# A change to a kernel

A Trainium2 kernel in Tile. Each change is traced through the code before it is run; then its result is given, and at the end why.

## The inputs

From the reference program:

~~~python
D_MODEL = 2048
BATCH = 1
SEQ = 256
DEPTH = 1
CHUNK = 64
PLE_DIM = 256
EPS = 1e-6
ATT_HEAD_DIM = 64
ATT_WIDTH = D_MODEL // 2
ATT_HEADS = ATT_WIDTH // ATT_HEAD_DIM
BAND_CHUNKS = 9
MAX_REL_DIST = 256
GLA_HEADS = 4
GLA_WIDTH = D_MODEL // 2
GLA_DV = GLA_WIDTH // GLA_HEADS
GLA_KEY_WIDTH = GLA_WIDTH // 2
GLA_DK = GLA_KEY_WIDTH // GLA_HEADS
GLA_GATE_RANK = 16
GLA_GATE_TAU = 16.0
MIX_WIDTH = ATT_WIDTH + GLA_WIDTH
IN_SPLITS = (ATT_WIDTH, ATT_WIDTH, ATT_WIDTH,
             GLA_KEY_WIDTH, GLA_KEY_WIDTH,
             GLA_WIDTH, GLA_WIDTH,
             GLA_GATE_RANK)
IN_PROJ_WIDTH = sum(IN_SPLITS)
D_FF = 5632
CONV_WIDTH = 3
HEAD_DIM = 128
ATTN_HEADS = 8
RET_HEADS = 8
ATTN_WIDTH = ATTN_HEADS * HEAD_DIM
RET_WIDTH = RET_HEADS * HEAD_DIM
MIX_WIDTH_2 = ATTN_WIDTH + RET_WIDTH
IN_COLS = 3 * ATTN_WIDTH + 4 * RET_WIDTH
D_FF_2 = -(-(8 * D_MODEL) // (3 * 256)) * 256
MOBA_BLOCK = 256
MOBA_TOPK = 3
MOBA_Q_CHUNK = 32
RET_CHUNK = 128
RMS_EPS = 1e-6
def setup_inputs(seed=0):
    out = dict(first_inputs(seed))
    for name, value in second_inputs(seed + 1).items():
        if name != "x":
            out[name + "_2"] = value
    return out
def setup_inputs(seed=0):
    import zlib
    import numpy as np
    out = dict(_drawn_inputs(seed))
    spreads = {}
    factors = {'b_ffn_conv': 3.295,
     'norm_ple_w': 5.771,
     'q_norm_2': 8.0,
     'k_norm_2': 8.0,
     'g_ret_2': 2.937,
     'g_ple_2': 22.1,
     'b_ple_gate_2': 200.0}
    for name, (base, spread) in spreads.items():
        noise = np.random.default_rng([zlib.crc32(name.encode()), seed]).standard_normal(out[name].shape)
        drawn = base * np.exp(spread * noise) if base else spread * noise
        out[name] = __import__('jax').numpy.asarray(drawn.astype(out[name].dtype))
    for name, factor in factors.items():
        out[name] = (out[name] * factor).astype(out[name].dtype)
    return out
~~~

## The kernel

This version passes the check below. Parts that the changes do not touch are left out, as marked.

~~~python
import numpy as np
import concourse.bass as bass
from concourse import mybir
F32 = mybir.dt.float32
F32R = mybir.dt.float32r
I32 = mybir.dt.int32
AF = mybir.ActivationFunctionType
ALU = mybir.AluOpType
PSUM = bass.MemoryType.PSUM
P = 128
T = 256
D = 2048
KT = D // P
FF = 5632
EPS = 1e-6
FMIN = float(np.finfo(np.float32).min)
NEG = -1e30
MIX_ORDER = (0, 1, 2, 3, 8, 9, 10, 11, 4, 5, 6, 7, 12, 13, 14, 15)
HALVES = ((0, 24), (24, 44))
def weight_plan():
    tiles = []
    full = tuple(range(KT))
    def gemm(n, kts, chunks):
        for ch in chunks:
            for i in range(0, len(kts), n):
                tiles.append((kts[i : i + n], ch))
    def even(name, lo, hi, step):
        return [[(name, c, c + step)] for c in range(lo, hi, step)]
    def wide(name, lo, hi):
        gemm(2, full, even(name, lo, hi, 512))
    def narrow(name, lo, hi, kts=full):
        gemm(4, kts, even(name, lo, hi, 256))
    def ffn(gate, up, off, down):
        for a, b in HALVES:
            gemm(4, full, [[(gate, c * P, c * P + P), (up, off + c * P, off + c * P + P)] for c in range(a, b)])
            narrow(down, 0, D, tuple(range(a, b)))
    def ple(gate, proj):
        for c in range(0, D, 512):
            narrow(gate, c, c + 512)
            gemm(2, (0, 1), even(proj, c, c + 512, 512))
# ... lines 41 to 55 left out
def plan_offsets(tiles):
    out, off = [], 0
    for kts, ch in tiles:
        f = len(kts) * sum(b - a for _, a, b in ch)
        out.append((off, f))
        off += P * f
    return out, off
VEC = [
# ... lines 64 to 68 left out
VOFF = {}
# ... lines 70 to 73 left out
NV = _o
class Net:
    LOADS = 7
    HI = 4
    LO = 3
    def __init__(self, nc, tc, pools, ins, out):
        self.nc, self.tc = nc, tc
        self.sp, self.wp, self.ps = pools
        self.ins, self.out = ins, out
        self.plan = weight_plan()
        self.offs, _ = plan_offsets(self.plan)
        self.i = 0
        self.raw, self.H, self.L = {}, {}, {}
        self.ev, self.side = [], []
        self.done = set()
        self.nacc = 0
        self.forced = []
    def t(self, tag, shape, dt=F32, bufs=1, name=None):
        return self.sp.tile(shape, dt, tag=tag, name=name or tag, bufs=bufs)
    def psum(self, tag, bufs):
        return self.ps.tile([P, 512], F32, tag=tag, name=tag, bufs=bufs)
    def acc(self):
        return self.ps.tile([P, 2, 512], F32, tag="acc", name="acc", bufs=2)
    def sc(self):
        return self.psum("sc", 2)
    def tr(self):
        return self.psum("tr", 1)
    def pv(self):
        return self.psum("pv", 1)
    def cut(self, i, part):
        f = self.offs[i][1]
        return slice(0, f) if part is None else slice(part * f // 2, (part + 1) * f // 2)
    def load(self, i, part=None):
        if i >= len(self.plan):
            return
        off, f = self.offs[i]
        if part in (None, 0):
            self.raw[i] = self.wp.tile([P, 1024], F32, tag="raw", name="raw", bufs=4)
        src = self.ins["weights"][off : off + P * f].rearrange("(p f) -> p f", p=P)
        a = self.cut(i, part)
        self.nc.sync.dma_start(self.raw[i][:, a], src[:, a])
    def split_hi(self, i, part=None):
        if i >= len(self.plan):
            return
        if part in (None, 0):
            self.H[i] = self.wp.tile([P, 1024], F32R, tag="wh", name="wh", bufs=5)
        a = self.cut(i, part)
        self.nc.scalar.activation(self.H[i][:, a], self.raw[i][:, a], AF.Copy)
    def split_lo(self, i, part=None):
        if i >= len(self.plan):
            return
        if part in (None, 0):
            self.L[i] = self.wp.tile([P, 1024], F32R, tag="wl", name="wl", bufs=4)
        a = self.cut(i, part)
        r = self.raw[i]
        if part in (None, 1):
            del self.raw[i]
        self.nc.vector.tensor_sub(self.L[i][:, a], r[:, a], self.H[i][:, a].bitcast(F32))
    def slot(self, nk):
        i = self.i
        self.i += 1
        self.split_hi(i + self.HI)
        self.split_lo(i + self.LO)
        self.load(i + self.LOADS)
        self.tick()
        assert len(self.plan[i][0]) == nk
        return self.H.pop(i), self.L.pop(i), self.offs[i][1] // nk
    def step(self, q, g):
        try:
            next(g)
        except StopIteration:
            q.remove(g)
    def tick(self):
        for g in self.ev[:2]:
            self.step(self.ev, g)
        if self.side:
            self.step(self.side, self.side[0])
    def need(self, key):
        n = 0
        while key not in self.done:
            n += 1
            assert n < 10000 and (self.ev or self.side), key
            self.tick()
        if n:
            self.forced.append((self.i, key, n))
    def freeing(self, c, g):
        for v in g:
            if v:
                self.done.add(("acc", c))
            else:
                yield
        self.done.add(("acc", c))
    def wait(self, key):
        while key not in self.done:
            yield
    def begin_chunk(self):
        c = self.nacc
        self.nacc += 1
        if c >= 2:
            self.need(("acc", c - 2))
        return c, self.acc()
    def mm(self, out, lhsT, rhs, start, stop, **kw):
        self.nc.tensor.matmul(out, lhsT, rhs, start=start, stop=stop, skip_group_check=True, **kw)
    def need_acts(self, acts):
        for a in acts:
            if a[1] is not None:
                self.need(a[1])
    def prod_p(self, acts, outs, apart):
        H, L, w = self.slot(2)
        for b, o in enumerate(outs):
            for k, (x, _) in enumerate(acts):
                sl = slice(k * w + b * P, k * w + b * P + P)
                self.mm(o, H[:, sl], x[:, :T], k == 0 and (apart or b % 2 == 0), False)
                self.mm(o, H[:, sl], x[:, T:], False, False)
                self.mm(o, L[:, sl], x[:, :T], False, k == 1)
    def prod_b(self, acts, acc):
        nk = len(acts)
        for g in range(0, nk, 4):
            self.need_acts(acts[g : g + 4])
            H, L, w = self.slot(4)
            assert w == 256
            for j in range(4):
                x, _ = acts[g + j]
                for b in range(2):
                    sl = slice(j * w + b * P, j * w + b * P + P)
                    self.mm(acc[:, b, :], H[:, sl], x, g + j == 0, False)
                    self.mm(acc[:, b, T:], L[:, sl], x[:, :T], False, g + j == nk - 1)
    def prod_a(self, acts, acc):
        nk = len(acts)
        for g in range(0, nk, 2):
            self.need_acts(acts[g : g + 2])
            H, L, w = self.slot(2)
            for j in range(2):
                x, _ = acts[g + j]
                for t in range(2):
# ... lines 209 to 214 left out
                    self.mm(o, x[:, ls], H[:, sl], False, g + j == nk - 1)
    def join(self, acc, dst):
        m = self.v2(self.t("tq", [P, 512], bufs=2))
        self.nc.scalar.activation(m, acc[:, :, T:], AF.Copy)
        yield
        self.nc.vector.tensor_add(dst, m, acc[:, :, :T])
    def chunk(self, kind, acts, evict):
        c, acc = self.begin_chunk()
        (self.prod_a if kind == "A" else self.prod_b)(acts, acc)
        self.ev.append(self.freeing(c, evict(acc)))
    def v2(self, ap):
        return ap.rearrange("p (b t) -> p b t", b=2)
    def bc2(self, ap):
        return ap.unsqueeze(1).broadcast_to([P, 2, ap.shape[-1]])
    def col(self, name, j):
        o = VOFF[name] + j
        return self.vec[:, o : o + 1]
    def rsqrt(self, y, m, n):
        nc = self.nc
        sh = self.t("nsh", [P, 16], I32, bufs=2)[:, :n]
        tt = self.t("nt", [P, 16], F32, bufs=2)[:, :n]
        nc.vector.tensor_single_scalar(sh, m.bitcast(I32), 1, ALU.logical_shift_right)
        nc.vector.tensor_scalar(y.bitcast(I32), sh, -1.0, float(0x5F3759DF), ALU.mult, ALU.add)
        nc.vector.tensor_scalar(m, m, -0.5, None, ALU.mult)
        for _ in range(3):
            nc.vector.tensor_mul(tt, y, y)
            nc.vector.tensor_mul(tt, tt, m)
            nc.vector.scalar_tensor_tensor(y, tt, 1.5, y, ALU.add, ALU.mult)
    def hi(self, R, j, src, scale):
        self.nc.scalar.activation(R[:, j, 0, :], src, AF.Copy, scale=scale)
    def lo(self, R, j, src, scale):
        self.nc.vector.scalar_tensor_tensor(R[:, j, 1, :], src, scale, R[:, j, 0, :].bitcast(F32), ALU.mult, ALU.subtract)
    def square(self, src, sq, first):
        if first:
            self.nc.scalar.activation(sq, src, AF.Square)
            return None
        s = self.v2(self.t("tq", [P, 512], bufs=2))
        self.nc.scalar.activation(s, src, AF.Square)
        return s
    def square_add(self, sq, s):
        if s is not None:
            self.nc.vector.tensor_add(sq, sq, s)
    def new_sq(self, tag="sq"):
        return self.v2(self.t(tag, [P, 512], bufs=1))
    def region(self, n, name):
        return self.t(f"R{n}", [P, 8, 2, T], F32R, name=name)
    def acts_of(self, regions, n, key):
        return [(regions[k // 8][:, k % 8].rearrange("p a t -> p (a t)"), (key, k)) for k in range(n)]
    def fold(self, sq):
        self.nc.vector.tensor_add(sq[:, 0, :], sq[:, 0, :], sq[:, 1, :])
    def col_sums(self, sq, ss=None, o=0):
        ss = self.pv() if ss is None else ss
        for t in range(2):
            self.mm(ss[:, o + t * P : o + t * P + P], sq[:, 0, t * P : t * P + P], self.ones, o == 0 and t == 0, True)
        return ss[:, o : o + 2 * P : P]
    def spread(self, colv, dst, b=None, o=0):
        b = self.pv() if b is None else b
        for t in range(2):
            self.mm(b[:, o + t * P : o + t * P + P], colv[:, t : t + 1].broadcast_to([P, P]), self.ident, o == 0 and t == 0, True)
        self.nc.scalar.activation(dst, b[:, o : o + T], AF.Copy)
    def row_scale(self, sq, key):
        nc = self.nc
        rc = self.t("rc", [P, 2], bufs=2)
        rb = self.t("rb", [P, T], bufs=2)
        def run():
            self.fold(sq)
            yield
            yield
            ss = self.col_sums(sq)
            m = self.t("nm", [P, 16], bufs=2)[:, :2]
            nc.vector.tensor_scalar(m, ss, 1.0 / D, EPS, ALU.mult, ALU.add)
            self.rsqrt(rc, m, 2)
            yield
            yield
            self.spread(rc, rb)
            self.done.add(key)
            yield
        return rc, rb, run()
    def consts(self):
        nc, ins = self.nc, self.ins
        self.vec = self.t("vec", [P, NV])
        self.ident = self.t("ident", [P, P])
        self.ones = self.t("ones", [P, P])
        nc.gpsimd.memset(self.ones, 1.0)
        nc.scalar.activation(self.ident[:, 0:1], self.ones[:, 0:1], AF.Copy)
        nc.scalar.dma_start(self.vec[:, 0:16], ins["vec"][:, 0:16])
        self.X = self.t("X", [P, KT, T])
    def late_consts(self):
        nc, ins = self.nc, self.ins
        nc.sync.dma_start(self.vec[:, 16:], ins["vec"][:, 16:])
        nc.sync.dma_start(self.ident, ins["ident"])
        self.gmask = self.t("gmask", [P, P], I32)
        nc.sync.dma_start(self.gmask, ins["gmask"])
    def build(self):
        nc = self.nc
        self.consts()
        R = [self.region(0, "h0a"), self.region(1, "h0b")]
        sq = self.new_sq()
        def x_in(k, n):
            nc.sync.dma_start(self.X[:, k : k + n, :], self.ins["xT"][:, k : k + n, :])
        def first(ks):
            for f in (self.hi, self.lo):
                for k in ks:
                    f(R[k // 8], k % 8, self.X[:, k, :], self.col("norm_mix_w", k))
            for k in ks:
                self.done.add(("h", k))
# ... lines 321 to 341 left out
        def rest():
            for q in range(4, 8):
                first([2 * q, 2 * q + 1])
                yield
            s = []
            for q in range(8):
                s.append(self.square(self.X[:, 2 * q : 2 * q + 2, :], sq, q == 0))
                if q % 2:
                    yield
                    while s:
                        self.square_add(sq, s.pop(0))
            yield
            yield from rs
            self.done.add("h_end")
        self.rc, self.rb, rs = self.row_scale(sq, "rs1")
        self.ev.append(rest())
        self.mix1(self.acts_of(R, KT, "h"))
        self.ffn(1)
        self.ple(1)
        self.mix2()
        self.ffn(2)
        self.ple(2)
        assert self.i == len(self.plan)
        while self.ev or self.side:
            self.tick()
    def mix1(self, acts):
        nc = self.nc
        rc, rb = self.rc, self.rb
        R3 = self.t("R3", [P, 2, 8, T], name="qk1")
        qT, kT = R3[:, 0], R3[:, 1]
        vg = self.t("S8b", [P, 2, 1024], name="vg")
        R4 = self.t("R4", [P, 4, 4, T], name="gla")
        gq, gk, ga, gz = (R4[:, i] for i in range(4))
        glr = self.t("glr", [P, 2, 16])
        def scaled_b(dst, scale):
            def ev(acc):
                w = self.t("tU", [P, 2, T + 2], bufs=2, name="w")[:, :, :T]
                yield from self.join(acc, w)
                yield 1
                nc.vector.scalar_tensor_tensor(dst, w, scale, self.bc2(rb), ALU.mult, ALU.mult)
                yield
            return ev
        def scaled_a(dst, c0, w, key=None, extra=None):
            def ev(acc):
                yield from self.wait("rs1")
                for t in range(2):
                    nc.scalar.activation(dst[:, t, c0 : c0 + w], acc[:, t, :w], AF.Copy, scale=rc[:, t : t + 1])
                    if extra is not None:
                        nc.vector.tensor_scalar(extra[:, t, :], acc[:, t, w : w + 16], rc[:, t : t + 1], None, ALU.mult)
                    yield
                if key:
                    self.done.add(key)
            return ev
        def evk(acc):
            yield from scaled_b(gk[:, 2:4], 1.0)(acc)
            self.done.add("gk")
        self.chunk("A", acts, scaled_a(vg, 0, 512))
        self.chunk("A", acts, scaled_a(vg, 512, 256))
        self.chunk("A", acts, scaled_a(vg, 768, 256, "vg", glr))
        st = {}
        self.side.append(self.gla(gq, gk, ga, gz, glr, vg, st))
        for c in range(2):
            self.chunk("B", acts, scaled_b(gq[:, 2 * c : 2 * c + 2], 128 ** -0.5))
        self.chunk("B", acts, scaled_b(gk[:, 0:2], 1.0))
        self.chunk("B", acts, evk)
        for c in range(4):
            self.chunk("B", acts, scaled_b(qT[:, 2 * c : 2 * c + 2], 0.125))
        for c in range(4):
            self.chunk("B", acts, scaled_b(kT[:, 2 * c : 2 * c + 2], 1.0))
        self.need(("go", 3))
        va = self.t("S8b", [P, 2, 1024], name="va")
        Y0 = self.region(2, "y1a")
        Y1 = self.region(4, "y1b")
        self.chunk("A", acts, scaled_a(va, 0, 512))
        self.chunk("A", acts, scaled_a(va, 512, 512, "va"))
        side = self.att1(qT, kT, va, Y0)
        self.side.append(side)
        def evr(c):
            def ev(acc):
                rg = self.t("g4", [P, 2, 512], name="rg")
                for t in range(2):
                    nc.scalar.activation(rg[:, t, :], acc[:, t, :], AF.Silu, scale=rc[:, t : t + 1])
                yield 1
                yield
                o, rs = st["o"], st["rs"]
                for h in range(2):
                    for t in range(2):
                        hh = 2 * c + h
                        seg = o[:, t, hh * 256 : hh * 256 + 256]
                        nc.vector.scalar_tensor_tensor(
                            seg, seg, rs[:, hh * 2 + t : hh * 2 + t + 1], rg[:, t, h * 256 : h * 256 + 256], ALU.mult, ALU.mult)
                yield
                pts = {}
                for h in range(3):
                    if h:
                        hh = 2 * c + h - 1
                        for b in range(2):
                            self.lo(Y1, 2 * hh + b, pts[h - 1][:, b * T : b * T + T], self.col("gla_norm_w", b))
                            self.done.add(("y", 8 + 2 * hh + b))
                        yield
                    if h < 2:
                        hh = 2 * c + h
                        pt = pts[h] = self.sc()
                        for b in range(2):
                            for t in range(2):
                                nc.tensor.transpose(pt[:, b * T + t * P : b * T + t * P + P],
                                                    o[:, t, hh * 256 + b * P : hh * 256 + b * P + P], self.ident)
                        for b in range(2):
                            self.hi(Y1, 2 * hh + b, pt[:, b * T : b * T + T], self.col("gla_norm_w", b))
                        yield
            return ev
        self.chunk("A", acts, evr(0))
        self.chunk("A", acts, evr(1))
        acts_y = self.acts_of([Y0, Y1], KT, "y")
        self.out_proj([acts_y[k] for k in MIX_ORDER], (0, 1), "norm_ffn_w", "f1")
    def out_proj(self, acts, regs, wname, key):
        R = [self.region(r, f"{key}{r}") for r in regs]
        sq = self.new_sq()
        self.hR, self.hkey = R, key
        self.rc, self.rb, rs = self.row_scale(sq, (key, "rs"))
        for c in range(8):
            n, acc = self.begin_chunk()
            self.prod_b(acts, acc)
            self.ev.append(self.ev_resid(n, acc, c, R, sq, wname, key, rs))
    def ev_resid(self, n, acc, c, R, sq, wname, key, rs):
        ks = (2 * c, 2 * c + 1)
        x = self.x_add(n, acc, c)
        for k in ks:
            self.hi(R[k // 8], k % 8, self.X[:, k, :], self.col(wname, k))
        s = self.square(x, sq, c == 0)
        yield
        for k in ks:
            self.lo(R[k // 8], k % 8, self.X[:, k, :], self.col(wname, k))
            self.done.add((key, k))
        self.square_add(sq, s)
        yield
        if c == 7:
            yield from rs
    def x_add(self, n, acc, c):
        x = self.X[:, 2 * c : 2 * c + 2, :]
        self.nc.vector.tensor_add(x, x, acc[:, :, :T])
        self.nc.vector.tensor_add(x, x, acc[:, :, T:])
        self.done.add(("acc", n))
        return x
    def att1(self, qT, kT, va, Y0):
        nc = self.nc
        bias, Pm, PT, st = {}, {}, {}, {}
        late = []
        def fetch(g):
            if g < 8:
                b = self.t("aB", [P, 2, T], bufs=2)
                nc.sync.dma_start(b, self.ins["bias"][:, 2 * g : 2 * g + 2, :])
                nc.gpsimd.memset(b[0:64, :, 192:256], FMIN)
                bias[g] = b
        def scores(h):
            if h % 2 == 0:
                fetch(h // 2 + 1)
            b = bias[h // 2][:, h % 2, :]
            hp, blk = slice((h % 2) * 64, (h % 2) * 64 + 64), h // 2
            s = self.sc()
            self.mm(s[:, 0:128], qT[hp, blk, 0:128], kT[hp, blk, 0:128], True, True)
            self.mm(s[:, 128:384], qT[hp, blk, 128:256], kT[hp, blk, :], True, True)
            late.append(self.softmax(h, s, [b[:, 128:256], b], FMIN, Pm))
        fetch(0)
        yield from self.wait("va")
        for s in range(21):
            while late:
                late.pop(0)()
            if 2 <= s < 18:
                self.turn(s - 2, Pm, PT)
            if s < 16:
                scores(s)
            if 4 <= s < 20:
                h = s - 4
                if h % 2 == 0:
                    st["pv"] = self.pv()
                self.values(h, PT, va, st["pv"][(h % 2) * 64 : (h % 2) * 64 + 64], slice(h * 64, h * 64 + 64))
                if h % 2 == 1:
                    late.append(self.hilo_plain(Y0, h // 2, st["pv"][:, :T], "y"))
            yield
    def softmax(self, h, s, masks, floor, Pm, scale=(None, None)):
        nc = self.nc
        p = self.t("aP", [P, 384], bufs=2)
        st = self.t("ast", [P, 8], bufs=3)
        segs = ((0, 128), (128, 384))
        for i, (a, b) in enumerate(segs):
            nc.vector.tensor_tensor_reduce(p[:, a:b], s[:, a:b], masks[i], 1.0, floor, ALU.add, ALU.max, st[:, i : i + 1])
        if scale[0] is None:
            nc.vector.tensor_scalar(st[:, 2:4], st[:, 0:2], -1.0, None, ALU.mult)
        else:
            for i in range(2):
                nc.vector.tensor_scalar(st[:, 2 + i : 3 + i], st[:, i : i + 1], scale[i], -1.0, ALU.mult, ALU.mult)
        for i, (a, b) in enumerate(segs):
            nc.scalar.activation(p[:, a:b], p[:, a:b], AF.Exp, bias=st[:, 2 + i : 3 + i],
                                 scale=1.0 if scale[i] is None else scale[i], accum_out=st[:, 4 + i : 5 + i])
        Pm[h] = p
        def rest():
            nc.vector.reciprocal(st[:, 6:8], st[:, 4:6])
            for i, (a, b) in enumerate(segs):
                nc.vector.tensor_scalar(p[:, a:b], p[:, a:b], st[:, 6 + i : 7 + i], None, ALU.mult)
        return rest
    def turn(self, h, Pm, PT):
        nc = self.nc
        p = Pm.pop(h)
        t = self.tr()
        for i in range(3):
            nc.tensor.transpose(t[:, i * P : i * P + P], p[:, i * P : i * P + P], self.ident)
        o = self.t("aT", [P, 384], bufs=2)
        nc.scalar.activation(o, t[:, :384], AF.Copy)
        PT[h] = o
    def values(self, h, PT, v, out, cols):
        p = PT.pop(h)
        self.mm(out[:, 0:T], v[:, 0, cols], p[:, 0:256], True, False)
        self.mm(out[:, P:T], v[:, 1, cols], p[:, 256:384], False, True)
    def hilo_plain(self, R, j, src, key):
        nc = self.nc
        raw = self.t("dk", [P, 384], bufs=2, name="aV")[:, :T]
        nc.scalar.activation(raw, src, AF.Copy)
        nc.scalar.activation(R[:, j, 0, :], raw, AF.Copy)
        def rest():
            nc.vector.tensor_sub(R[:, j, 1, :], raw, R[:, j, 0, :].bitcast(F32))
            self.done.add((key, j))
        return rest
    def gla(self, gq, gk, ga, gz, glr, vg, st):
# ... lines 566 to 569 left out
        nc.sync.dma_start(up16, self.ins["up16"])
        yield from self.wait("vg")
        reset = self.t("g4", [P, 1024], name="greset")
        nc.gpsimd.memset(reset, 1.0)
        nc.gpsimd.memset(reset.rearrange("p (c t) -> p c t", t=64)[:, :, 0:1], 0.0)
        pt = self.tr()
# ... lines 576 to 582 left out
        for g in range(2):
            z = self.sc()
            for b in range(2):
                j = 2 * g + b
                self.mm(z[:, b * T : b * T + T], up16[:, j * P : j * P + P], glT, b == 0, True)
            for b in range(2):
                j = 2 * g + b
                nc.vector.tensor_scalar(gz[:, j, :], z[:, b * T : b * T + T], self.col("b_gla_gate", j), None, ALU.add)
        yield
        nc.scalar.activation(af, zf, AF.Abs)
        nc.scalar.activation(af, af, AF.Exp, scale=-1.0)
        yield
        nc.scalar.activation(af, af, AF.Ln, bias=1.0)
        nc.vector.scalar_tensor_tensor(zf, zf, 0.0, af, ALU.min, ALU.subtract)
        yield
        nc.vector.tensor_tensor_scan(af, reset, zf, 0.0, ALU.mult, ALU.add)
# ... lines 599 to 601 left out
        ch = lambda a: a.rearrange("p (c t) -> p c t", t=64)
        nc.scalar.activation(ge, af, AF.Exp, scale=1.0 / 16)
        yield from self.wait("gk")
        nc.vector.tensor_mul(qf, qf, ge)
        nc.vector.tensor_copy(dec.unsqueeze(2), ch(ge)[:, :, 63:64])
        yield
        nc.vector.tensor_sub(ch(zf), ch(af)[:, :, 63:64].broadcast_to([P, 16, 64]), ch(af))
        nc.scalar.activation(ge, af, AF.Exp, scale=-1.0 / 16)
        nc.scalar.activation(zf, zf, AF.Exp, scale=1.0 / 16)
        yield
        nc.vector.tensor_mul(ge, ge, kf)
        yield
        nc.vector.tensor_mul(zf, zf, kf)
        yield
        kinv = ge.rearrange("p (a t) -> p a t", a=4)
        o = self.t("S8a", [P, 2, 1024], name="go")
        ss = self.t("gss", [P, 8])
        rs = self.t("grs", [P, 8])
        st["o"], st["rs"] = o, rs
        ams, kes, Ss = {}, {}, {}
        nc.gpsimd.memset(af, 0.0)
        def first(h):
            am = ams[h] = self.v2(ga[:, h, :])
            kt = self.tr()
            at = self.sc()
            for t in range(2):
                ts = slice(t * P, t * P + P)
                nc.tensor.transpose(kt[:, ts], gz[:, h, ts], self.ident)
                self.mm(at[:, ts], kinv[:, h, ts], gq[:, h, ts], True, True)
            ke = kes[h] = self.t("ty", [P, 512], bufs=3, name="gke")[:, :T]
            nc.scalar.activation(ke, kt[:, :T], AF.Copy)
            nc.vector.copy_predicated(am, self.bc2(self.gmask), self.v2(at[:, :T]))
        def second(h):
# ... lines 635 to 637 left out
            S = Ss[h] = self.t("gS", [P, 3, T])
# ... lines 639 to 677 left out
    def ffn(self, blk):
        nc = self.nc
        hk = self.hkey
        acts = self.acts_of(self.hR, KT, hk)
# ... lines 682 to 684 left out
        key = f"p{blk}"
        for half, (a, b) in enumerate(HALVES):
            G = [self.region(r, f"g{blk}{half}{r}") for r in regs]
# ... lines 688 to 692 left out
            if half:
# ... lines 694 to 696 left out
                R = [self.region(r, f"hp{r}") for r in hn]
# ... lines 698 to 707 left out
    def ev_add(self, n, acc, c):
        self.x_add(n, acc, c)
        yield
    def put_g(self, G, gk, j, src):
        nc = self.nc
        hi, lo = G[j // 8][:, j % 8, 0, :], G[j // 8][:, j % 8, 1, :]
        nc.scalar.activation(hi, src, AF.Copy)
        yield
        nc.vector.tensor_sub(lo, src, hi.bitcast(F32))
        self.done.add((gk, j))
        yield
    def ev_glu1(self, c, cl, G, gk, rb, rskey):
        nc = self.nc
        def ev(acc):
            u = self.t("tU", [P, 2, T + 2], bufs=2)
            nc.gpsimd.memset(u[:, :, 0:2], 0.0)
            v = u[:, :, 2 : T + 2]
            yield from self.join(acc, v)
            yield 1
            yield from self.wait(rskey)
            nc.vector.tensor_mul(v, v, self.bc2(rb))
            y = self.v2(self.t("ty", [P, 512], bufs=3))
            for b in range(2):
                j = b * 44 + c
                nc.scalar.activation(y[:, b, :], u[:, b, 0:T], AF.Identity, scale=self.col("cw0", j), bias=self.col("b_ffn_conv", j))
            yield
            for b in range(2):
                j = b * 44 + c
                nc.vector.scalar_tensor_tensor(y[:, b, :], u[:, b, 1 : T + 1], self.col("cw1", j), y[:, b, :], ALU.mult, ALU.add)
                nc.vector.scalar_tensor_tensor(y[:, b, :], u[:, b, 2 : T + 2], self.col("cw2", j), y[:, b, :], ALU.mult, ALU.add)
            nc.scalar.activation(y[:, 0, :], y[:, 0, :], AF.Gelu_apprx_tanh)
            yield
            nc.vector.tensor_mul(y[:, 1, :], y[:, 0, :], y[:, 1, :])
            yield from self.put_g(G, gk, cl, y[:, 1, :])
        return ev
    def ev_glu2(self, c, cl, G, gk, rb, rskey):
        nc = self.nc
        def ev(acc):
            w = self.v2(self.t("ty", [P, 512], bufs=3))
            yield from self.join(acc, w)
            yield 1
            yield from self.wait(rskey)
            nc.vector.tensor_mul(w, w, self.bc2(rb))
            nc.scalar.activation(w[:, 0, :], w[:, 0, :], AF.Silu)
            yield
            nc.vector.tensor_mul(w[:, 1, :], w[:, 0, :], w[:, 1, :])
            yield from self.put_g(G, gk, cl, w[:, 1, :])
# ... lines 755 to 771 left out
        acts = self.acts_of(self.hR, KT, hk)
# ... lines 773 to 795 left out
    def ev_gate(self, blk, c, sig, rb, rskey):
        nc = self.nc
        def ev(acc):
            s = self.v2(self.t("ty", [P, 512], bufs=3))
            yield from self.join(acc, s)
            yield 1
            yield from self.wait(rskey)
            nc.vector.tensor_mul(s, s, self.bc2(rb))
            if blk == 1:
                nc.scalar.activation(s, s, AF.Sigmoid)
            else:
                for b in range(2):
                    nc.scalar.activation(s[:, b, :], s[:, b, :], AF.Sigmoid, bias=self.col("b_ple_gate_2", 2 * c + b))
            sig.append(s)
            yield
# ... lines 811 to 865 left out
    def mix2(self):
        nc, ins = self.nc, self.ins
        ex = self.ex
        acts = self.acts_of(ex["R"], KT, "m2")
        rf = self.t("rc", [P, 2], bufs=2, name="rf")
        rfb = self.t("rb", [P, T], bufs=2, name="rfb")
        sc = {}
# ... lines 873 to 878 left out
        def prep():
            yield from self.wait(("ple", 1, 3))
            rc = sc["c"] = self.t("rc", [P, 2], bufs=2, name="rc2")
            rb = self.t("rb", [P, T], bufs=2, name="rb2")
            self.fold(ex["sq"])
# ... lines 884 to 892 left out
            nc.vector.tensor_scalar(m[:, 0:2], ss, 1.0 / D, EPS, ALU.mult, ALU.add)
            nc.vector.reciprocal(r2, m[:, 0:2])
            nc.vector.scalar_tensor_tensor(m[:, 2:4], ssw, 1.0 / D, r2, ALU.mult, ALU.mult)
            nc.vector.tensor_scalar(m[:, 2:4], m[:, 2:4], EPS, None, ALU.add)
            self.rsqrt(y, m, 4)
            nc.vector.tensor_copy(rf, y[:, 0:2])
            nc.vector.tensor_mul(rc, y[:, 0:2], y[:, 2:4])
            nc.vector.tensor_mul(r2, rc, rc)
            nc.vector.tensor_scalar(r2, r2, 1.0 / P, None, ALU.mult)
            self.done.add("rs2")
            yield
            yield
            b = self.pv()
            self.spread(rf, rfb, b)
            self.spread(rc, rb, b, T)
            yield
            for i in range(2):
                nc.vector.tensor_mul(tr_[:, i, :], tr_[:, i, :], rb)
            self.done.add("tabR")
            yield
            for j in range(8):
                x = self.X[:, 2 * j : 2 * j + 2, :]
                nc.vector.tensor_mul(x, x, self.bc2(rfb))
                yield
            self.done.add("x2")
        self.side.append(prep())
        R1 = self.t("R1", [P, 2, 8, T], name="aqk")
        R4 = self.t("R4", [P, 2, 8, T], name="rqk")
        rsq = self.t("rsq", [P, 2, 8])
        def ev_norm(c, which):
            def ev(acc):
                yield from self.wait("rs2")
                zs, sqs = [], []
                ss = self.t("rss", [P, 2, 4])
                zs, w = [], None
                for t in range(2):
                    a4 = acc[:, t, :].rearrange("p (h d) -> p h d", h=4)
                    sq = self.t("tq", [P, 512], bufs=2)
                    sqs.append(sq)
                    nc.scalar.activation(sq, acc[:, t, :], AF.Square)
                    if t:
                        nc.vector.tensor_add(zs[0], zs[0], w)
                    z = self.t("ty", [P, 512], bufs=3).rearrange("p (h d) -> p h d", h=4)
                    w = self.t("ty", [P, 512], bufs=3).rearrange("p (h d) -> p h d", h=4)
                    zs.append(z)
                    cs = tabs[:, 2 * which, t, :].unsqueeze(1).broadcast_to([P, 4, P])
                    nc.vector.tensor_mul(z, a4, cs)
                    for h in range(2):
                        a, b = slice(h * 64, h * 64 + 64), slice(64 - h * 64, 128 - h * 64)
                        sn = tabs[:, 2 * which + 1, t, a].unsqueeze(1).broadcast_to([P, 4, 64])
                        nc.vector.tensor_mul(w[:, :, a], a4[:, :, b], sn)
                    yield
                yield 1
                nc.vector.tensor_add(zs[1], zs[1], w)
                for t in range(2):
                    nc.vector.tensor_reduce(ss[:, t, :], sqs[t].rearrange("p (h d) -> p h d", h=4), mybir.AxisListType.X, ALU.add)
                for t in range(2):
                    nc.vector.tensor_scalar(ss[:, t, :], ss[:, t, :], r2[:, t : t + 1], EPS, ALU.mult, ALU.add)
                yield
                rs = self.t("rsk", [P, 2, 4])
                flat = lambda a: a.rearrange("p a b -> p (a b)")
                self.rsqrt(flat(rs), flat(ss), 8)
                for t in range(2):
                    dst = rsq[:, t, 4 * c : 4 * c + 4] if which == 0 else rs[:, t, :]
                    nc.vector.tensor_scalar(dst, rs[:, t, :], sc["c"][:, t : t + 1], 128 ** -0.5 if which == 0 else 1.0, ALU.mult, ALU.mult)
                yield
                for t in range(2):
                    if which:
                        nc.vector.tensor_mul(zs[t], zs[t], rs[:, t, :].unsqueeze(2).broadcast_to([P, 4, P]))
                yield
                yield
                for t in range(2):
                    pt = self.sc()
                    for h in range(4):
                        nc.tensor.transpose(pt[:, h * P : h * P + P], zs[t][:, h, :], self.ident)
                    nc.scalar.activation(R1[:, which, 4 * c : 4 * c + 4, t * P : t * P + P],
                                         pt.rearrange("p (h d) -> p h d", h=4), AF.Copy)
                    yield
            return ev
        def ev_a(dst, c0, key=None):
            def ev(acc):
                yield from self.wait("rs2")
                for t in range(2):
                    nc.scalar.activation(dst[:, t, c0 : c0 + 512], acc[:, t, :], AF.Copy, scale=sc["c"][:, t : t + 1])
                    yield
                if key:
                    self.done.add(key)
            return ev
        def ev_rope(c, which):
            def ev(acc):
                v = self.t("tU", [P, 2, T + 2], bufs=2, name="w")[:, :, :T]
                yield from self.join(acc, v)
                yield 1
                yield from self.wait("tabR")
                z = R4[:, which, 2 * c : 2 * c + 2, :]
                w = self.v2(self.t("ty", [P, 512], bufs=3))
                nc.vector.tensor_mul(z, v, self.bc2(tr_[:, 0, :]))
                yield
                for h in range(2):
                    a, b = slice(h * 64, h * 64 + 64), slice(64 - h * 64, 128 - h * 64)
                    nc.vector.tensor_mul(w[a], v[b], tr_[b, 1, :].unsqueeze(1).broadcast_to([64, 2, T]))
                yield
                nc.vector.tensor_add(z, z, w)
                yield
# ... lines 997 to 1003 left out
        self.chunk("A", acts, ev_a(av, 512, "av"))
        Y0 = self.region(0, "y2a")
        def att():
            yield from self.wait("av")
            yield from self.att2(R1, av, rsq, mask, Y0)
            self.done.add("att2")
        self.side.append(att())
        for w in range(2):
            for c in range(4):
                self.chunk("B", acts, ev_rope(c, w))
        rv = self.t("S8b", [P, 2, 1024], name="rv")
        self.chunk("A", acts, ev_a(rv, 0))
        self.chunk("A", acts, ev_a(rv, 512, "rv"))
        st = {}
        def ret():
            yield from self.ret2(R4, rv, st)
        self.side.append(ret())
        def evg(c):
            def ev(acc):
                rg = self.t("g4", [P, 2, 512], name="rg")
                for t in range(2):
                    nc.scalar.activation(rg[:, t, :], acc[:, t, :], AF.Silu, scale=sc["c"][:, t : t + 1])
                yield 1
                yield
                yield from self.wait(("ro", c))
                o, rs = st["o"], st["rs"]
                for h in range(4):
                    hh = 4 * c + h
                    for t in range(2):
                        seg = o[:, t, hh * P : hh * P + P]
                        nc.vector.scalar_tensor_tensor(seg, seg, rs[:, hh * 2 + t : hh * 2 + t + 1],
                                                       rg[:, t, h * P : h * P + P], ALU.mult, ALU.mult)
                    if h % 2:
                        yield
                yield
                pts = {}
                for g in range(3):
                    if g:
                        for h in range(2):
                            hh = 4 * c + 2 * g - 2 + h
                            self.lo(Y1, hh, pts[g - 1][:, h * T : h * T + T], self.col("g_ret_2", hh))
                            self.done.add(("z", 8 + hh))
                    if g < 2:
                        pt = pts[g] = self.sc()
                        for h in range(2):
                            hh = 4 * c + 2 * g + h
                            for t in range(2):
                                nc.tensor.transpose(pt[:, h * T + t * P : h * T + t * P + P], o[:, t, hh * P : hh * P + P], self.ident)
                        for h in range(2):
                            hh = 4 * c + 2 * g + h
                            self.hi(Y1, hh, pt[:, h * T : h * T + T], self.col("g_ret_2", hh))
                        yield
            return ev
        self.need("att2")
        Y1 = self.region(1, "y2b")
        self.chunk("A", acts, evg(0))
        self.chunk("A", acts, evg(1))
        self.need("x2")
        self.out_proj(self.acts_of([Y0, Y1], KT, "z"), (2, 3), "g_ffn_2", "f2")
    def att2(self, R1, av, rsq, mask, Y0):
        Pm, PT, late = {}, {}, []
        for s in range(13):
            while late:
                late.pop(0)()
            if 2 <= s < 10:
                self.turn(s - 2, Pm, PT)
            if s < 8:
                q, k = R1[:, 0, s], R1[:, 1, s]
                x = self.sc()
                self.mm(x[:, 0:128], q[:, 0:128], k[:, 0:128], True, True)
                self.mm(x[:, 128:384], q[:, 128:256], k[:, :], True, True)
                late.append(self.softmax(s, x, [mask[:, 128:256], mask], NEG, Pm,
                                         (rsq[:, 0, s : s + 1], rsq[:, 1, s : s + 1])))
            if 4 <= s < 12:
                h = s - 4
                o = self.pv()
                self.values(h, PT, av, o, slice(h * P, h * P + P))
                late.append(self.hilo_plain(Y0, h, o[:, :T], "z"))
            yield
    def ret2(self, R4, rv, st):
        nc = self.nc
        o = self.t("S8a", [P, 2, 1024], name="ro")
        ss = self.t("gss2", [P, 16])
        rs = self.t("grs2", [P, 16])
        st["o"], st["rs"] = o, rs
        sT, po = {}, None
        dks = {}
        def fetch(h):
            if h < 8:
                dks[h] = self.t("dk", [P, 384], bufs=2)
                nc.sync.dma_start(dks[h], self.ins["decay"][:, h, :])
        fetch(0)
        yield from self.wait("rv")
        def decayed(h):
            fetch(h + 1)
            dk = dks.pop(h)
            q, k = R4[:, 0, h], R4[:, 1, h]
            s = self.sc()
            self.mm(s[:, 0:256], k[:, 0:128], q[:, :], True, True)
            self.mm(s[:, 256:384], k[:, 128:256], q[:, 128:256], True, True)
            d = self.t("aP", [P, 384], bufs=2, name="sT")
            nc.vector.tensor_mul(d, s[:, :384], dk)
            sT[h] = d
        for h in range(10):
            if h >= 2:
                g = h - 2
                d = sT.pop(g)
                hs = slice(g * P, g * P + P)
                if g % 2 == 0:
                    po = self.pv()
                b = (g % 2) * T
                self.mm(po[:, b : b + P], d[:, 0:128], rv[:, 0, hs], True, True)
                self.mm(po[:, b + P : b + T], d[:, 128:256], rv[:, 0, hs], True, False)
                self.mm(po[:, b + P : b + T], d[:, 256:384], rv[:, 1, hs], False, True)
                if g % 2 == 1:
                    sq = self.t("tq", [P, 512], bufs=2)
                    nc.scalar.activation(sq, po, AF.Square)
                    nc.vector.tensor_reduce(ss[:, 2 * g - 2 : 2 * g + 2], sq.rearrange("p (h d) -> p h d", h=4), mybir.AxisListType.X, ALU.add)
                    for t in range(2):
                        nc.scalar.activation(o[:, t, (g - 1) * P : (g + 1) * P].rearrange("p (h d) -> p h d", h=2),
                                             po.rearrange("p (h t d) -> p h t d", h=2, t=2)[:, :, t, :], AF.Copy)
                if g % 4 == 3:
                    m = self.t("nm", [P, 16], bufs=2)[:, :8]
                    nc.vector.tensor_scalar(m, ss[:, 2 * g - 6 : 2 * g + 2], 1.0 / P, EPS, ALU.mult, ALU.add)
                    self.rsqrt(rs[:, 2 * g - 6 : 2 * g + 2], m, 8)
                    self.done.add(("ro", g // 4))
            if h < 8:
                decayed(h)
            yield
def tables():
# ... lines 1134 to 1137 left out
    def cs(inv):
        ang = (pos[:, None] * inv[None, :]).astype(np.float64)
        return np.cos(ang).astype(f), np.sin(ang).astype(f)
    ca, sa = cs(inv_a)
    C = np.concatenate([ca, ca], 1)
    S = np.concatenate([-sa, sa], 1)
# ... lines 1144 to 1168 left out
        dst = flat[off : off + P * f].reshape(P, n, f // n)
# ... lines 1170 to 1182 left out
    def up(a, n):
        return a.T.reshape(n, P, a.shape[0]).transpose(1, 0, 2)
# ... lines 1185 to 1192 left out
def body(nc, tc, ins, out):
    with tc.tile_pool(name="sp", bufs=1) as sp, tc.tile_pool(name="wp", bufs=1) as wp, \
            tc.tile_pool(name="ps", bufs=1, space=PSUM) as ps:
        with tc.manual_schedule():
            net = Net(nc, tc, (sp, wp, ps), ins, out)
            net.build()
    return net
def kernel(**inputs):
# ... lines 1201 to 1205 left out
    ins = {n: nc.dram_tensor(n, a.shape, mybir.dt.from_np(a.dtype), kind="ExternalInput").ap() for n, a in arrays.items()}
    out = nc.dram_tensor("out", (P, KT, T), F32, kind="ExternalOutput").ap()
# ... lines 1208 to 1213 left out
~~~

## The check

Each version is built for the chip and then run in the instruction-level simulator with its race detector on. The run must end, and the outputs must be finite and agree with the reference within bounds. A version can fail by a data race, a semaphore race, a deadlock, NaN or inf, wrong values, a read of memory that it has not written, or a refusal by the build. The simulator fills memory that was never written with NaN and refuses most reads of bytes that still belong to an earlier tile. Tile gives a tile its slot at its first write; tiles of one tag take their slots in the order in which the code first writes them, while other ready work may be reordered; a deadlock over slots is found when the kernel is built.

## Change 1, to the kernel above

~~~diff
--- before.py
+++ after.py
@@ -351,8 +351,8 @@
                     while s:
                         self.square_add(sq, s.pop(0))
             yield
+            yield
             yield from rs
-            self.done.add("h_end")
         self.rc, self.rb, rs = self.row_scale(sq, "rs1")
         self.ev.append(rest())
         self.mix1(self.acts_of(R, KT, "h"))
@@ -373,12 +373,13 @@
         R4 = self.t("R4", [P, 4, 4, T], name="gla")
         gq, gk, ga, gz = (R4[:, i] for i in range(4))
         glr = self.t("glr", [P, 2, 16])
-        def scaled_b(dst, scale):
+        def scaled_b(dst, scale, key=None):
             def ev(acc):
                 w = self.t("tU", [P, 2, T + 2], bufs=2, name="w")[:, :, :T]
                 yield from self.join(acc, w)
                 yield 1
                 nc.vector.scalar_tensor_tensor(dst, w, scale, self.bc2(rb), ALU.mult, ALU.mult)
+                self.done.add(key)
                 yield
             return ev
         def scaled_a(dst, c0, w, key=None, extra=None):
@@ -407,15 +408,14 @@
         for c in range(4):
             self.chunk("B", acts, scaled_b(qT[:, 2 * c : 2 * c + 2], 0.125))
         for c in range(4):
-            self.chunk("B", acts, scaled_b(kT[:, 2 * c : 2 * c + 2], 1.0))
+            self.chunk("B", acts, scaled_b(kT[:, 2 * c : 2 * c + 2], 1.0, ("kT", c)))
         self.need(("go", 3))
         va = self.t("S8b", [P, 2, 1024], name="va")
         Y0 = self.region(2, "y1a")
         Y1 = self.region(4, "y1b")
-        self.chunk("A", acts, scaled_a(va, 0, 512))
-        self.chunk("A", acts, scaled_a(va, 512, 512, "va"))
-        side = self.att1(qT, kT, va, Y0)
-        self.side.append(side)
+        self.side.append(self.att1(qT, kT, va, Y0))
+        self.chunk("A", acts, scaled_a(va, 0, 512, ("va", 0)))
+        self.chunk("A", acts, scaled_a(va, 512, 512, ("va", 1)))
         def evr(c):
             def ev(acc):
                 rg = self.t("g4", [P, 2, 512], name="rg")
@@ -431,24 +431,24 @@
                         nc.vector.scalar_tensor_tensor(
                             seg, seg, rs[:, hh * 2 + t : hh * 2 + t + 1], rg[:, t, h * 256 : h * 256 + 256], ALU.mult, ALU.mult)
                 yield
-                pts = {}
-                for h in range(3):
-                    if h:
-                        hh = 2 * c + h - 1
-                        for b in range(2):
-                            self.lo(Y1, 2 * hh + b, pts[h - 1][:, b * T : b * T + T], self.col("gla_norm_w", b))
-                            self.done.add(("y", 8 + 2 * hh + b))
-                        yield
-                    if h < 2:
-                        hh = 2 * c + h
-                        pt = pts[h] = self.sc()
-                        for b in range(2):
-                            for t in range(2):
-                                nc.tensor.transpose(pt[:, b * T + t * P : b * T + t * P + P],
-                                                    o[:, t, hh * 256 + b * P : hh * 256 + b * P + P], self.ident)
-                        for b in range(2):
-                            self.hi(Y1, 2 * hh + b, pt[:, b * T : b * T + T], self.col("gla_norm_w", b))
-                        yield
+                pts = []
+                for h in range(2):
+                    hh = 2 * c + h
+                    pt = self.sc()
+                    pts.append(pt)
+                    for b in range(2):
+                        for t in range(2):
+                            nc.tensor.transpose(pt[:, b * T + t * P : b * T + t * P + P],
+                                                o[:, t, hh * 256 + b * P : hh * 256 + b * P + P], self.ident)
+                    for b in range(2):
+                        self.hi(Y1, 2 * hh + b, pt[:, b * T : b * T + T], self.col("gla_norm_w", b))
+                yield
+                for h in range(2):
+                    hh = 2 * c + h
+                    for b in range(2):
+                        self.lo(Y1, 2 * hh + b, pts[h][:, b * T : b * T + T], self.col("gla_norm_w", b))
+                        self.done.add(("y", 8 + 2 * hh + b))
+                yield
             return ev
         self.chunk("A", acts, evr(0))
         self.chunk("A", acts, evr(1))
@@ -503,7 +503,9 @@
             self.mm(s[:, 128:384], qT[hp, blk, 128:256], kT[hp, blk, :], True, True)
             late.append(self.softmax(h, s, [b[:, 128:256], b], FMIN, Pm))
         fetch(0)
-        yield from self.wait("va")
+        yield from self.wait(("kT", 3))
+        yield
+        yield
         for s in range(21):
             while late:
                 late.pop(0)()
@@ -513,6 +515,7 @@
                 scores(s)
             if 4 <= s < 20:
                 h = s - 4
+                yield from self.wait(("va", h // 8))
                 if h % 2 == 0:
                     st["pv"] = self.pv()
                 self.values(h, PT, va, st["pv"][(h % 2) * 64 : (h % 2) * 64 + 64], slice(h * 64, h * 64 + 64))
@@ -612,6 +615,7 @@
         nc.vector.tensor_mul(ge, ge, kf)
         yield
         nc.vector.tensor_mul(zf, zf, kf)
+        yield
         yield
         kinv = ge.rearrange("p (a t) -> p a t", a=4)
         o = self.t("S8a", [P, 2, 1024], name="go")
@@ -902,6 +906,7 @@
             self.done.add("rs2")
             yield
             yield
+            yield
             b = self.pv()
             self.spread(rf, rfb, b)
             self.spread(rc, rb, b, T)
@@ -1033,26 +1038,25 @@
                         seg = o[:, t, hh * P : hh * P + P]
                         nc.vector.scalar_tensor_tensor(seg, seg, rs[:, hh * 2 + t : hh * 2 + t + 1],
                                                        rg[:, t, h * P : h * P + P], ALU.mult, ALU.mult)
-                    if h % 2:
-                        yield
-                yield
-                pts = {}
-                for g in range(3):
-                    if g:
-                        for h in range(2):
-                            hh = 4 * c + 2 * g - 2 + h
-                            self.lo(Y1, hh, pts[g - 1][:, h * T : h * T + T], self.col("g_ret_2", hh))
-                            self.done.add(("z", 8 + hh))
-                    if g < 2:
-                        pt = pts[g] = self.sc()
-                        for h in range(2):
-                            hh = 4 * c + 2 * g + h
-                            for t in range(2):
-                                nc.tensor.transpose(pt[:, h * T + t * P : h * T + t * P + P], o[:, t, hh * P : hh * P + P], self.ident)
-                        for h in range(2):
-                            hh = 4 * c + 2 * g + h
-                            self.hi(Y1, hh, pt[:, h * T : h * T + T], self.col("g_ret_2", hh))
-                        yield
+                yield
+                pts = []
+                for g in range(2):
+                    pt = self.sc()
+                    pts.append(pt)
+                    for h in range(2):
+                        hh = 4 * c + 2 * g + h
+                        for t in range(2):
+                            nc.tensor.transpose(pt[:, h * T + t * P : h * T + t * P + P], o[:, t, hh * P : hh * P + P], self.ident)
+                    for h in range(2):
+                        hh = 4 * c + 2 * g + h
+                        self.hi(Y1, hh, pt[:, h * T : h * T + T], self.col("g_ret_2", hh))
+                yield
+                for g in range(2):
+                    for h in range(2):
+                        hh = 4 * c + 2 * g + h
+                        self.lo(Y1, hh, pts[g][:, h * T : h * T + T], self.col("g_ret_2", hh))
+                        self.done.add(("z", 8 + hh))
+                yield
             return ev
         self.need("att2")
         Y1 = self.region(1, "y2b")
@@ -1079,6 +1083,7 @@
                 o = self.pv()
                 self.values(h, PT, av, o, slice(h * P, h * P + P))
                 late.append(self.hilo_plain(Y0, h, o[:, :T], "z"))
+            yield
             yield
     def ret2(self, R4, rv, st):
         nc = self.nc
~~~

### Trace

1. The diff, hunk by hunk.
- `rest()`: one more `yield`; `done.add("h_end")` removed.
- `scaled_b` gains `key` and adds it after its write; kT chunks carry `("kT", c)`.
- `att1` joins `side` before the two va chunks, whose keys become `("va", 0)` and `("va", 1)`. Touches S8b (va) and R3 (kT).
- `evr`: both `sc` PSUM tiles (tag sc, bufs 2) are written, then a `yield`, then both `lo` reads.
- `att1`: waits `("kT", 3)` plus two yields. The wait on `("va", h // 8)` stands between `scores(s)` and `values(...)`. Touches tags aB, sc, aP, tr, aT, pv.
- `gla`: one more yield after `zf`. `prep`: one more yield before `pv()`.
- `evg`: two `sc` tiles across a yield, and fewer yields in the multiply loop.
- `att2`: two yields per step.

2. `h_end` and the key None. No printed line waits on `"h_end"`; parts of build and gla are left out, so that is settled only for printed lines. `self.done.add(key)` with None adds None to a set. `need_acts` skips None and no printed wait names it. Nothing follows.

3. kT and qT before the scores. `scaled_b` runs `join` (ACT copy, yield, DVE add), then `yield 1`, which `freeing` consumes without pausing, then the multiply and the key. The kT3 write is therefore emitted on its second tick. Earlier chunks entered `ev` four slots sooner and take the same steps, so all qT and kT writes precede `("kT", 3)`. Closed by `yield from self.wait(("kT", 3))`.

4. Column halves of va. `values` reads `slice(h * 64, h * 64 + 64)`. h=0 reads 0:64 and h=7 reads 448:512, both written by the first chunk. h=8 reads 512:576 and h=15 reads 960:1024, both from the second. `h // 8` gives 0 and 1, matching the keys. No unwritten column is read.

5. Tick count for att1, counted from the first slot of va chunk 0, assuming gla has left `side`. The tail of gla is left out, so this is the assumption. Each "A" chunk has 8 slots and `slot` ticks once before its matmuls.
- Tick 1: kT3 join copy; att1 does `fetch(0)` and waits.
- Tick 2: kT3 key added; att1 takes its first bare yield. Tick 3: its second.
- Ticks 4, 5, 6, 7: s = 0, 1, 2, 3. Tick 8: s = 4.
- The evictor of va chunk 0 is appended after tick 8. It writes t=0 at tick 9 and t=1 at tick 10, and adds `("va", 0)` at tick 11.
- If `need(("go", 3))` has already forced kT3 out, att1 starts with the key present and s = 4 comes at about tick 7, one later for each remaining gla step.

6. What is emitted at s = 4, tick 8? After the `late` items `turn(2)` runs: transposes into `tr`, then `o = self.t("aT", [P, 384], bufs=2)` and `nc.scalar.activation(o, t[:, :384], AF.Copy)`. `PT[0]` (s=2) and `PT[1]` (s=3) hold both aT slots. The third aT tile needs the slot of `PT[0]`, whose last reader is `values(0)`, not yet emitted. Then `scores(4)` is emitted, and the generator stops at `yield from self.wait(("va", 0))`.

7. Was this order harmless before? There `values(0)` followed `turn(2)` and `scores(4)` in the same step, and va was complete through `self.wait("va")`. ScalarE could stand at the copy while TensorE went on to `values(0)`, which needed only `PT[0]` and finished va. The slot came free and ScalarE resumed. The old version closes because nothing `values(0)` needed stood behind the copy.

8. And now? `values(0)` reads `va[:, 0, 0:64]` and `va[:, 1, 0:64]`. Both are written by `nc.scalar.activation(dst[:, t, c0 : c0 + w], ...)` at ticks 9 and 10, behind the aT copy of tick 8 on ScalarE. The Trainium skill's PSUM page states that ScalarE's queue is strict FIFO. The chain is:
- the copy into aT #3 waits for the release of aT #1 by `values(0)`;
- `values(0)` waits for the va writes on ScalarE;
- the va writes stand behind the copy.
Later `split_hi` instructions also stand behind the copy. This is a cycle wherever `manual_schedule` keeps the written order per engine. It would dissolve if the builder moved the va writes past the blocked copy, or if gla left at least two more steps, putting s = 4 at tick 10.

9. The second wait, s = 12. If s = 4 resumed at tick 11, s = 12 falls at tick 19. The evictor of va chunk 1 writes at ticks 17 and 18 and adds its key at tick 19, before `side` is stepped. No block there.

10. Two `sc` tiles in `evr`: can att1 ask for a third between writes and `lo`? On the tick count of step 9, evr(0) is appended after tick 24: Silu at 25, multiplies at 26, both tiles at 27. att1's last `scores` is s = 15 at tick 22, and s = 20 is at 27. No third request; evr(1) comes 8 slots later.

11. The same in `evg`, counted from the first slot of its chunk, with att already gone from `side`. `rv` is keyed at tick 3, so h = 0 is there and h = 7, the last `decayed`, is at tick 10. `ro 0` is keyed at h = 5, tick 8. evg(0) is appended after tick 8: Silu at 9, multiplies at 10, both tiles at 11, beside h = 8, which takes no `sc`. It closes by one tick.

12. att2's extra yield falls after each step's `values`, so no tile gains a reader that comes later relative to its slot mates. `need("att2")` still ticks until it ends. The extra yield in `prep` precedes `pv()`. The one in `gla` precedes `kinv` and the `go` tile. Nothing opens in the printed lines.

13. Weighing. The columns, keys and `sc` holds close. The one fault found is the aT slot cycle at s = 4: the copy by `turn(2)` precedes the va evictions on ScalarE, while the slot it needs is freed only by a matmul reading va. Doubt remains over gla's unseen tail and over how far the builder reorders under `manual_schedule`. The forecast is a slot deadlock found at build; failing that, a pass, with the tick-11 `sc` hold in `evg` as the riskiest remaining access.

Verdict before the run: it deadlocks (chance of passing: 41 in 100).

### Result

The version deadlocked.

~~~text
DeadlockException: Deadlock detected!
Tile aT_2155 (needed by I-2156, InstActivation from kernel.py::553) is waiting for a slot of tag 'aT' (without tag= or offset=, a tile's tag is its name) of pool 'sp' (bufs=2); all of that tag's slots are held by aT_2078, aT_2118.
Tile raw_2206 (needed by I-2207, InstDMACopy from kernel.py::114) is waiting for a slot of tag 'raw' (without tag= or offset=, a tile's tag is its name) of pool 'wp' (bufs=4); all of that tag's slots are held by raw_2069, raw_2109, raw_2146, raw_2187.
If the tiles on a line above must be live at the same time, raise bufs= for their tag or give some of them another tag.
  line 1213, in kernel: with _tile.TileContext(nc) as tc:
~~~

## Trying a fix

Steps 6 to 8 found it. aT_2155 is the third aT tile, written by I-2156 (line 553); aT_2078 and aT_2118 are PT[0] and PT[1]. raw_2206, for I-2207 at line 114, is the starvation behind. The va wait must precede turn(s - 2).

~~~diff
--- before.py
+++ after.py
@@ -510,4 +510,6 @@
             while late:
                 late.pop(0)()
+            if 4 <= s < 20:
+                yield from self.wait(("va", (s - 4) // 8))
             if 2 <= s < 18:
                 self.turn(s - 2, Pm, PT)
@@ -516,5 +518,4 @@
             if 4 <= s < 20:
                 h = s - 4
-                yield from self.wait(("va", h // 8))
                 if h % 2 == 0:
                     st["pv"] = self.pv()
~~~

At s = 4 the generator now pauses before the third aT copy, so both va writes precede it on ScalarE and values(0) can free PT[0]. At s = 12 the second key guards alike. The pause holds no pv tile and only sc tiles whose reads are emitted. Step 15 stays at tick 22, before evr takes both sc tiles. The left-out gla tail and the one-tick margin in evg remain the risks; a pass is likely. Chance of passing: 83 in 100.

The patched version passed the check.

The run confirms that the patched order builds and passes; the patched version was not run on a chip. It does not test the `evr` and `evg` tile holds alone. The patch cures the fault for the check: both `va` writes are now emitted before the blocked copy. It gives up a little of the change's overlap, since `turn(2)` and `scores(4)` now wait for the first `va` key, though `scores(4)` reads no `va`.

## Why change 1 failed

The deciding rule is order on one engine: ScalarE work keeps its written order here, which is inferred from `manual_schedule` and the message together, and the Trainium skill's PSUM page calls that queue strict FIFO. A copy that waits for a slot therefore holds back every `va` write emitted after it. In the original kernel `yield from self.wait("va")` before the loop gave the protection.

On a chip. The build stops while the instructions are being ordered, so no program exists and nothing reaches a chip.

The trace in hindsight. The forecast before the first run was right. Step 8 decided it, with step 6 for the slots and step 5 for the ticks. One remark in step 8 is false: two more gla steps would put s = 4 at tick 9, whether or not kT3 had been forced out, and the t=1 write of `va` at tick 10 would still stand behind the copy; three are needed to put s = 4 at tick 10. Step 5 assumed that gla has left `side`, and its tail is left out; the deadlock shows that s = 4 came before at least one of the two `va` writes, which agrees with step 5, though it does not show its exact tick numbers. Step 8's doubt, whether the builder would move the `va` writes past the blocked copy, is settled: it did not. Its remark that later `split_hi` instructions stand behind the copy fits the `raw` line. Steps 10 and 11 rest on the same tick counting; the patched version keeps the two-tile `sc` code and passed.

To carry over. When a wait on a producer's key is moved inside a software-pipelined generator, check every tile first written before that wait: if the slot it must take is freed only by work after the wait that itself needs the awaited producer, and that producer is emitted later on the engine of that first write, or needs work that is, the slots deadlock where that engine keeps its written order.
